# A change to a kernel

A Trainium2 kernel in raw Bass. Each change is traced through the code before it is run; then its result is given, and at the end why.

## The inputs

From the reference program:

~~~python
D_MODEL = 1024
BATCH = 1
SEQ = 512
DEPTH = 1
GRID_W = 64
CTX_LEN = 256
CTX_CHUNK = 64
N_MOD = 6
EPS = 1e-6
HG_HEADS = 8
HG_HEAD_K = 128
HG_HEAD_V = D_MODEL // HG_HEADS
HG_KEY = HG_HEADS * HG_HEAD_K
HG_VAL = HG_HEADS * HG_HEAD_V
GLA_HEADS = 4
GLA_KEY = D_MODEL // 2
GLA_VAL = D_MODEL
GLA_HEAD_K = GLA_KEY // GLA_HEADS
GLA_HEAD_V = GLA_VAL // GLA_HEADS
GLA_GATE_RANK = 16
GLA_GATE_NORMALIZER = 16.0
IN_SIZES = (HG_KEY, HG_KEY, HG_KEY, HG_VAL, HG_VAL,
            GLA_KEY, GLA_KEY, GLA_VAL, GLA_VAL, GLA_GATE_RANK, GLA_GATE_RANK,
            D_MODEL, D_MODEL)
D_IN = 3 * HG_KEY + 2 * HG_VAL + 2 * GLA_KEY + 2 * GLA_VAL + 2 * GLA_GATE_RANK + 2 * D_MODEL
PEER_HEADS = 8
PEER_N_KEYS = 128
PEER_EXPERTS = PEER_N_KEYS * PEER_N_KEYS
PEER_QUERY_DIM = 256
PEER_SUB_DIM = PEER_QUERY_DIM // 2
PEER_TOPK = 16
PEER_BLOCK = 128
DEPTH_2 = 2
N_MIXERS = 2
N_MLA = (DEPTH_2 + 1) // 2
N_SSM = DEPTH_2 // 2
MLA_HEADS = 8
QK_NOPE = 128
QK_ROPE = 64
V_DIM = 128
def setup_inputs(seed=0):
    out = dict(first_inputs(seed))
    for name, value in second_inputs(seed + 1).items():
        if name != "x":
            out[name + "_2"] = value
    return out
def setup_inputs(seed=0):
    import zlib
    import numpy as np
    out = dict(_drawn_inputs(seed))
    spreads = {}
    factors = {'ctx': 3.577,
     'c_ctx': 5.181,
     'ada_b': 3.529,
     'hgrn_norm_g': 4.296,
     'gla_gk_w': 3.053,
     'gla_gk_b': 8.0,
     'gla_norm_g': 5.169,
     'norm_ffn_g': 8.0,
     'peer_wq': 3.45,
     'peer_k1': 3.535,
     'peer_k2': 3.52,
     'peer_u': 3.854,
     'peer_v': 3.451,
     'mla_q_norm_2': 8.0,
     'mla_kv_norm_2': 8.0,
     'ssm_log_dt_2': 61.936,
     'ssm_a_re_2': 64.0,
     'ssm_a_im_2': 56.2,
     'ssm_b_re_2': 64.0,
     'ssm_b_im_2': 64.0,
     'ssm_c_re_2': 64.0,
     'ssm_c_im_2': 64.0,
     'ssm_b_glu_2': 64.0,
     'mlp_b1_2': 8.0,
     'mlp_b2_2': 6.099,
     'mod_mix_b_2': 8.0,
     'mod_ffn_b_2': 5.087,
     'ln_mix_b_2': 3.738,
     'ln_ffn_b_2': 3.894}
    for name, (base, spread) in spreads.items():
        noise = np.random.default_rng([zlib.crc32(name.encode()), seed]).standard_normal(out[name].shape)
        drawn = base * np.exp(spread * noise) if base else spread * noise
        out[name] = jnp.asarray(drawn.astype(out[name].dtype))
    for name, factor in factors.items():
        out[name] = (out[name] * factor).astype(out[name].dtype)
    return out
~~~

## The kernel

This version passes the check below. Parts that the changes do not touch are left out, as marked.

~~~python
import concourse.bass as bass
from concourse import mybir
from contextlib import ExitStack
import math
import numpy as np
F32 = mybir.dt.float32
U32 = mybir.dt.uint32
I32 = mybir.dt.int32
F32R = mybir.dt.float32r
ALU = mybir.AluOpType
ACT = mybir.ActivationFunctionType
AXX = mybir.AxisListType.X
P = 128
T = 512
TC = 256
D = 1024
KT = D // P
# ... lines 18 to 24 left out
PEER_H, NKEY, TOPK = 8, 128, 16
TT = T // P
# ... lines 27 to 44 left out
    def do(self, ins):
        self.n += 1
        ins.then_inc(self.sem, 1)
# ... lines 48 to 51 left out
    def then(self, ins):
        self.do(ins)
        self.sync()
    def loop(self, n, per, body):
        at = self.n
# ... lines 57 to 67 left out
class Phase:
# ... lines 69 to 75 left out
    def sb(self, name, shape, dt=F32):
        return self.ctx.enter_context(self.nc.sbuf_tensor(f"{self.name}_{name}", shape, dt))
    def banks(self, name, n=1):
        return self.ctx.enter_context(self.nc.psum_tensor(f"{self.name}_{name}", [P, n * 512], F32))
    def sems(self, *names):
        out = [self.nc.alloc_semaphore(f"{self.name}_{n}") for n in names]
        SPENT.extend(out)
        return out if len(out) > 1 else out[0]
# ... lines 84 to 95 left out
class Modulation:
    def __init__(self, nc, K, ph, d, first, tiles, R, vecs, ring=None, rows=None, prod=None):
        self.nc, self.K, self.d, self.first, self.tiles, self.vecs = nc, K, d, first, tiles, vecs
        V = len(vecs)
        self.ring = ph.sb("mod_ring", [P, R, D]) if ring is None else ring
        self.rows = ph.sb("c_rows", [P, V, D]) if rows is None else rows
# ... lines 102 to 106 left out
        for n, (row, _) in enumerate(self.vecs):
# ... lines 108 to 111 left out
        V = len(self.vecs)
# ... lines 113 to 120 left out
        V = len(self.vecs)
# ... lines 122 to 126 left out
    def sum(self, act, n):
        for u, (_, at) in enumerate(self.vecs):
            V = len(self.vecs)
            act.wait_ge(*((self.multiplied, n + 1) if u == V - 1 else (self.silu, n + 2)))
            self.nc.scalar.activation(self.prod[:, u, :], self.prod[:, u, :], ACT.Copy,
                                      accum_out=self.K.mod[:, bass.ds(n + at, 1)]).then_inc(self.summed, 1)
    def finish(self, eng, V_):
        V, n = len(self.vecs), self.tiles
        st = Steps(eng, self.v)
        b = VEC["mod_b"][0] + self.first
        eng.wait_ge(self.summed, V * (n + 1))
        for _, at in self.vecs:
# ... lines 139 to 142 left out
def front(nc, K, d):
    MT, BY_ROWS = 16, 6
    order = [n for pair in zip(range(BY_ROWS, 2 * BY_ROWS), range(BY_ROWS)) for n in pair] + list(range(2 * BY_ROWS, MT))
    with Phase(nc, "front") as ph:
# ... lines 147 to 152 left out
        rows = ph.sb("c_rows", [P, 2, D])
# ... lines 154 to 309 left out
NPR = T // PR
def heads_phase(nc, K, d, name, w_dram, heads, vt, gate_norm, y, scan_scale, lora=False):
# ... lines 312 to 318 left out
    with Phase(nc, name) as ph:
# ... lines 320 to 327 left out
        hp, hcp = K.hp, K.hcp
        wp = ph.sb("w_parts", [P, 2, 2, KT * P], F32R)
# ... lines 330 to 348 left out
        if lora:
# ... lines 350 to 352 left out
            flat = state[:].rearrange("p d n v -> p (d n v)")
# ... lines 354 to 360 left out
        if hg:
            po = ph.banks("o_ps")
            o_ps = [po]
        else:
            o_ps = [pkv[:, u * T:(u + 1) * T] for u in range(vt)]
        ready = K.hg_ready if hg else ph.sems(*[f"w_ready{i}" for i in range(R)])
        (w_hi, w_lo, proj_done, stored, sig_done, key_done, ln_done, z_min, z_exp, dif_done, exp_done, prep_done, tr_done, tr_stored,
         s_done, mask_done, kv_done, state_done, q_exp, q_ready, o_done, osq_done, sum_done, sum_read, rstd_done, sg_done, sg_ready,
         y_done, v, a) = ph.sems(
# ... lines 370 to 372 left out
        h_full, h_hi, h_lo, gr_in, gr_hi, gr_lo, gr_done, gr_stored, zeroed = ph.sems(
# ... lines 374 to 404 left out
        def _(pe):
# ... lines 406 to 440 left out
            def kvs(h, dr):
# ... lines 442 to 448 left out
                first = NPR - 1 if dr == 0 else 0
# ... lines 450 to 587 left out
        def _(act):
            A = nc.scalar.activation
            st = Steps(act, a)
            def high(m):
                if m < heads * NW:
                    act.wait_ge(ready[m % R], 16 * (m // R + 1))
                    A(wp[:, m % 2, 0, :], ring[m % R], ACT.Copy).then_inc(w_hi, 1)
# ... lines 595 to 616 left out
            def log_sigmoid(H, dr):
                act.wait_ge(z_min, 2 * H + dr + 1)
                st.then(A(na[:], na[:], ACT.Exp))
                A(na[:], na[:], ACT.Ln, bias=1.0).then_inc(ln_done, 1)
# ... lines 621 to 643 left out
            def squares(h):
                for u in range(vt):
# ... lines 646 to 648 left out
                    A((osq, rstd)[u][:], o_ps[u][:, 0:T], ACT.Square).then_inc(osq_done, 1)
            def root(h):
                act.wait_ge(sum_done, h + 1)
                A(rstd[:], psc[:], ACT.Ln, scale=1.0 / (P * vt), bias=EPS).then_inc(sum_read, 1)
                act.wait_ge(sum_read, h + 1)
                A(rstd[:], rstd[:], ACT.Exp, scale=-0.5).then_inc(rstd_done, 1)
            def gates(h):
# ... lines 656 to 659 left out
            if hg:
                high(0)
                for src, dst in ((K.h, hp), (K.hc, hcp)):
                    for k in range(KT):
                        act.wait_ge(h_full, (0 if dst is hp else KT) + k + 1)
# ... lines 665 to 744 left out
        def _(dve):
# ... lines 746 to 805 left out
            def query_decay(h):
                dve.wait_ge(q_exp, h + 1)
                V.tensor_tensor(q_dec[:], q_dec[:], q_sb[:].unsqueeze(1).to_broadcast([P, 2, T]), ALU.mult).then_inc(q_ready, 1)
# ... lines 809 to 825 left out
            def gates(h):
# ... lines 827 to 837 left out
            if hg:
                def modulated(n):
                    src, gain, shift = ((K.h, K.gs_mix, 0), (K.hc, K.gs_ctx, MOD_TILES))[n // KT]
                    k = n % KT
                    V.tensor_scalar(src[:, k, :], src[:, k, :], gain[:, k:k + 1], K.mod[:, shift + k:shift + k + 1], ALU.mult,
                                    ALU.add).then_inc(h_full, 1)
                def first_low(m):
                    dve.wait_ge(w_hi, m + 1)
                    V.tensor_tensor(wp[:, m, 1, :], ring[m], wp[:, m, 0, :].bitcast(F32), ALU.subtract).then_inc(w_lo, 1)
# ... lines 847 to 906 left out
def mix_out(nc, K, d, yp, merged, merged_lo, merged_hi, ring):
    SIG, BRANCH, WO = (0, 2 * KT), (KT, 3 * KT), 4 * KT
    TILES, BANKS, AHEAD, SPARE = 5 * KT, 6, 3, 28
    with Phase(nc, "mix_out") as ph:
        raw, ready = K.out_slots.raw, K.out_slots.ready
        R = WeightSlots.R
        wp = ph.sb("w_parts", [P, 4, 2, KT * P], F32R)
# ... lines 914 to 921 left out
        (x_in, w_hi, w_lo, used, y_hi, y_lo, sig_done, gated, product_done, m_full, m_hi, m_lo, x_done, sq_done, sq_added, sum_done,
         a) = ph.sems(
# ... lines 924 to 960 left out
        def _(g):
            G = nc.gpsimd
            g.dma_start(M.rows[:, 0, :], d["c_rows"][0].partition_broadcast(P)).then_inc(M.rows_in, 16)
# ... lines 964 to 1016 left out
        def _(act):
            A = nc.scalar.activation
            st = Steps(act, a)
            def high(n):
# ... lines 1021 to 1025 left out
                A(wp[:, n % 4, 0, :], raw[:, n % R, :], ACT.Copy).then_inc(w_hi, 1)
# ... lines 1027 to 1077 left out
        def _(dve):
            V = nc.vector
            def low(n):
# ... lines 1081 to 1083 left out
                V.tensor_tensor(wp[:, n % 4, 1, :], raw[:, n % R, :], wp[:, n % 4, 0, :].bitcast(F32), ALU.subtract).then_inc(w_lo, 1)
# ... lines 1085 to 1143 left out
def parts_product(nc, out, w, x, ks, start, stop, wait=None):
    for k in ks:
        if wait is not None:
            wait(k)
        for n, (a, b) in enumerate(((0, 0), (0, 1), (1, 0))):
            last = nc.tensor.matmul(out, w(a, k), x(b, k), start=start and k == ks[0] and n == 0,
                                    stop=stop and k == ks[-1] and n == 2)
    return last
# ... lines 1152 to 1159 left out
        for s in range(self.R):
            sp.dma_start(self.raw[:, s, :], w(s)).then_inc(self.ready[s], 16)
U_HEAD = 6
# ... lines 1163 to 1168 stand in the diff
        self.d, self.raw = d, raw
        self.ready = [nc.alloc_semaphore(f"peer_raw_in{i}") for i in range(self.R)]
        SPENT.extend(self.ready)
    def tile(self, p):
        if p < QU:
            h, j = divmod(p, 2 + U_HEAD)
            return self.d["peer_wq"][2 * h + j] if j < 2 else self.d["peer_u"][h * U_HEAD + j - 2]
        if p < FRONT:
            return self.d["peer_u"][p - 2 * PEER_H]
        return self.d["peer_v"][p - FRONT]
# ... lines 1179 to 1181 left out
        for p in range(self.R):
            self.load(sp, p)
def u_place(n):
# ... lines 1185 to 1206 stand in the diff
            n = math.prod(shape)
            at[0] += n
            return flat[:, at[0] - n:at[0]]
        q_sb = part(2, T).rearrange("p (s t) -> p s t", s=2)
        full = part(2, T).rearrange("p (s t) -> p s t", s=2)
        rest = part(TT, 2 * P).rearrange("p (t n) -> p t n", t=TT)
        val = part(2, TT, NK).rearrange("p (s t n) -> p s t n", s=2, t=TT)
        idx = part(2, TT, NK).bitcast(U32).rearrange("p (s t n) -> p s t n", s=2, t=TT)
        idxf = part(2, TT, NK).rearrange("p (s t n) -> p s t n", s=2, t=TT)
        cand = part(TT, NK, NK).rearrange("p (t a b) -> p t a b", t=TT, a=NK)
        pick = part(TT, NK, NK).rearrange("p (t a b) -> p t a b", t=TT, a=NK)
        top = part(TT, NK).rearrange("p (t n) -> p t n", t=TT)
        topi = part(TT, NK).bitcast(U32).rearrange("p (t n) -> p t n", t=TT)
# ... lines 1220 to 1229 stand in the diff
                       rows=flat[:, 3 * quarter:3 * quarter + D].rearrange("p (s t) -> p s t", s=1),
                       prod=flat[:, 3 * quarter + D:3 * quarter + 2 * D].rearrange("p (s t) -> p s t", s=1))
        banks = ph.banks("banks", 8)
        a_ps = banks[:, 0:2 * T]
        q_ps = banks[:, 2 * T:4 * T]
# ... lines 1235 to 1240 stand in the diff
            return banks[:, b * T:(b + 1) * T]
        e_done, h_hi, h_full, h_lo = ph.sems("e_done", "h_hi", "h_full", "h_lo")
        ORDER = list(range(1, KT)) + [0]
        (keys_in, w_hi, w_lo, v_lo, used, q_done, q_stored, s_done, s_read, a_done, gelu_done, cst, logit_done,
         exp_done, sel_done, tr_done, tr_stored, rows_done, cols_done, g_done, g_stored, weighted, p_hi, p_lo, o_done, v, passed) = ph.sems(
            "keys_in", "w_hi", "w_lo", "v_lo", "tile_used", "q_done", "q_stored", "scores_done", "scores_read", "a_done",
# ... lines 1247 to 1262 stand in the diff
            sp.dma_start(keys[:], d["peer_keys"]).then_inc(keys_in, 16)
            def store(n):
                sp.wait_ge(gelu_done, n + 1)
                sp.dma_start(acts[n], stage[:, n % 4, :]).then_inc(stored[n % 4], 16)
            def load_pair(n):
# ... lines 1268 to 1271 left out
                sp.dma_start(act_in_sb[:, n % 4, :], acts[n]).then_inc(act_in[n % 4], 16)
                sp.wait_ge(slab_out[n // 32], 16 * TT)
                sp.dma_start(gate_in_sb[:, n % 4], g_h[n]).then_inc(gate_in[n % 4], 16)
# ... lines 1275 to 1293 left out
                sp.wait_ge(v_lo, V_TILES - R + s + 1)
                sp.dma_start(ring.raw[:, s, :], d["mla_win"][s]).then_inc(K.win_in[s], 16)
        @block.gpsimd
# ... lines 1297 to 1306 stand in the diff
            for s in range(MG):
                g.dma_start(M.ring[:, s, :], d["w_mod"][48 + s]).then_inc(M.ready[s], 16)
            M.start_mul(g, nc.gpsimd)
# ... lines 1310 to 1324 left out
        def _(pe):
            def weights(p):
                return lambda a, k: wp[:, p % 2, a, k * P:(k + 1) * P]
# ... lines 1328 to 1352 left out
                    last.then_inc(s_done, 1)
            def up(n):
                p = u_place(n)
# ... lines 1356 to 1363 stand in the diff
                pe.wait_ge(cols_done, g + 1)
                if g >= 2:
                    pe.wait_ge(g_stored, g - 1)
                for t in range(G):
                    last = nc.tensor.matmul(g_ps[:, b * 1024 + t * P:b * 1024 + (t + 1) * P], rows[:, b, t, :], cols[:, b, t, :],
# ... lines 1369 to 1371 left out
            for h in range(PEER_H):
# ... lines 1373 to 1376 left out
                    query(h, 1)
                up(n)
# ... lines 1379 to 1384 stand in the diff
            n += AHEAD - 1
            pe.wait_ge(sel_done, 1)
            pe.wait_ge(q_stored, 2 * PEER_H)
            pe.wait_ge(s_read, 2 * PEER_H)
            for w in range(3):
                for t in range(TT):
                    last = nc.tensor.transpose(t_ps[:, w * T + t * P:w * T + (t + 1) * P], sel[:, w, t, :], K.ident[:])
# ... lines 1392 to 1395 left out
            for tt in range(TT):
# ... lines 1397 to 1401 left out
                for j in range(TAILS[tt]):
                    up(n)
                    n += 1
            assert n == U_TILES
            for n in range(V_TILES):
# ... lines 1407 to 1409 left out
                for k in range(KT):
                    if n == 0 and k == 2:
# ... lines 1412 to 1418 stand in the diff
                    elif k == KT - 1:
                        last.then_inc(used, 1)
            for i, k in enumerate((0, 2, 4, 6, 7)):
# ... lines 1422 to 1425 left out
                last = nc.tensor.matmul(o_ps(0), K.ones[:], K.h[:, k, :], start=i == 0, stop=i == 4)
            last.then_inc(sum_done, 1)
        @block.scalar
        def _(act):
            A = nc.scalar.activation
            def high(p):
# ... lines 1432 to 1434 left out
                A(wp[:, p % 2, 0, :], ring.raw[:, p % R, :], ACT.Copy).then_inc(w_hi, 1)
# ... lines 1436 to 1441 left out
            def up(n):
                p = u_place(n)
# ... lines 1444 to 1450 stand in the diff
                if n >= 2:
                    act.wait_ge(used, FRONT + n - 1)
                A(pp[:, n % 2, 0, :], wact[:, n % 2, :], ACT.Copy).then_inc(p_hi, 1)
            def gate(g):
                b, at = g % 2, g % groups
                act.wait_ge(g_done, g + 1)
                if g >= groups and at == 0:
                    for s in slab_out:
                        act.wait_ge(s, 16 * (g // groups))
                A(slab[:, :, at * G:(at + 1) * G].rearrange("p i t -> p t i"),
                  g_ps[:, b * 1024:b * 1024 + G * P].rearrange("p (t i) -> p t i", t=G), ACT.Copy).then_inc(g_stored, 1)
            def parts_high(i):
                k = ORDER[i]
                g, b = K.gs_ffn[:, k:k + 1], K.mod[:, 24 + k:25 + k]
                act.wait_ge(e_done, i + 1)
                A(hp[:, 0, k, :], K.h[:, k, :], ACT.Identity, scale=g, bias=b).then_inc(h_hi, 1)
# ... lines 1467 to 1477 stand in the diff
                store_q(h, 1)
                for j in range(U_HEAD):
                    up(n + j)
                n += U_HEAD
            for j in range(AHEAD - 2):
                up(n + j)
            n += AHEAD - 2
            act.wait_ge(logit_done, 1)
            A(sel[:, 2], sel[:, 2], ACT.Exp).then_inc(exp_done, 1)
            up(n)
            up(n + 1)
            n += 2
# ... lines 1490 to 1495 stand in the diff
                            act.dma_start(gates[tt][:, s * quarter:(s + 1) * quarter],
                                          flat[:, s * quarter:(s + 1) * quarter]).then_inc(slab_out[s], 16)
                    if between(g):
                        up(n)
                        n += 1
                for j in range(TAILS[tt]):
                    if n == U_TILES - 1:
# ... lines 1503 to 1524 left out
            A(K.h[:, 0, :], o_ps(0), ACT.Ln, scale=1.0 / D, bias=EPS).then_inc(root, 1)
# ... lines 1526 to 1529 left out
        def _(dve):
            V = nc.vector
            st = Steps(dve, v)
            def first_low(p):
                dve.wait_ge(w_hi, p + 1)
                V.tensor_tensor(wp[:, p, 1, :], ring.raw[:, p, :], wp[:, p, 0, :].bitcast(F32), ALU.subtract).then_inc(w_lo, 1)
# ... lines 1536 to 1540 left out
            def parts_low(i):
                k = ORDER[i]
                dve.wait_ge(h_hi, i + 1)
                dve.wait_ge(h_full, i + 1)
                V.tensor_tensor(hp[:, 1, k, :], full[:, i % 2, :], hp[:, 0, k, :].bitcast(F32), ALU.subtract).then_inc(h_lo, 1)
# ... lines 1546 to 1556 left out
            def top16(src, values, indices, n):
# ... lines 1558 to 1564 left out
                for t in range(TT):
                    st.do(V.max(values[:, t, 8:16], rest[:, t, 0:n]))
                st.sync(passed)
# ... lines 1568 to 1573 stand in the diff
                    dve.wait_ge(s_done, 2 * h + s + 1)
                    dve.sem_inc(passed, 1)
                    top16(lambda t: s_ps[:, s * T + t * P:s * T + (t + 1) * P], val[:, s], idx[:, s], P)
                    V.tensor_copy(idxf[:, s], idx[:, s]).then_inc(s_read, 1)
                st.then(V.tensor_tensor(cand[:], val[:, 0].unsqueeze(3).to_broadcast([P, TT, NK, NK]),
                                        val[:, 1].unsqueeze(2).to_broadcast([P, TT, NK, NK]), ALU.add))
                dve.sem_inc(passed, 1)
                top16(lambda t: cand[:, t].rearrange("p a b -> p (a b)"), top, topi, NK * NK)
                last = V.tensor_tensor(sel[:, 2, :, at], top, top[:, :, 0:1].to_broadcast([P, TT, NK]), ALU.subtract)
                if h == PEER_H - 1:
# ... lines 1584 to 1586 left out
                st.then(V.tensor_copy(rc, rc_u))
                for s in range(2):
                    st.then(V.tensor_tensor(pick, rc[:, s].unsqueeze(3).to_broadcast([P, TT, NK, NK]),
# ... lines 1590 to 1616 stand in the diff
                if n == 0:
                    dve.wait_ge(slab_out[1], 16 * TT)
                if n >= 2:
                    dve.wait_ge(p_lo, n - 1)
                V.tensor_tensor(wact[:, n % 2, :], act_in_sb[:, n % 4, :], gate_in_sb[:, n % 4].rearrange("p b t -> p (b t)"),
                                ALU.mult).then_inc(weighted, 1)
            def act_low(n):
                dve.wait_ge(p_hi, n + 1)
                V.tensor_tensor(pp[:, n % 2, 1, :], wact[:, n % 2, :], pp[:, n % 2, 0, :].bitcast(F32), ALU.subtract).then_inc(p_lo, 1)
            def low(n):
                p = FRONT + n
                dve.wait_ge(w_hi, p + 1)
                V.tensor_tensor(wp[:, p % 2, 1, :], ring.raw[:, p % R, :], wp[:, p % 2, 0, :].bitcast(F32), ALU.subtract).then_inc(v_lo, 1)
# ... lines 1630 to 1639 left out
            for k in range(KT):
                dve.wait_ge(o_done, k + 1)
                V.scalar_tensor_tensor(out=K.x[:, k, :], in0=o_ps(k), scalar=K.mod[:, 40 + k:41 + k],
                                       in1=K.x[:, k, :], op0=ALU.mult, op1=ALU.add).then_inc(x_done, 1)
            dve.wait_ge(M.v, 1)
            for s in range(4):
                st.do(V.tensor_scalar(K.ops[:, s, :], K.mod[:, 48 + 24 * s + 8:48 + 24 * s + 24], 1.0, None, ALU.add))
            st.sync()
def lay_out_peer(w):
    u = w["peer_u"][0].reshape(NKEY, NKEY, KT, P)
    return {
# ... lines 1651 to 1656 stand in the diff
    so, sf, sn = 2 * l, 2 * l + 1, 2 * l + 2
    last_ln = out is not None
    HT = FF // P // 2
# ... lines 1660 to 1664 left out
    TILES = NEXT + (0 if last_ln else KT)
# ... lines 1666 to 1668 left out
    BANKS, AHEAD, GROUP, SPARE = 6, 3, 3, 28
# ... lines 1670 to 1673 left out
    with Phase(nc, f"ffn{l}") as ph:
# ... lines 1675 to 1677 left out
        wp = ph.sb("w_parts", [P, 4, 2, KT * P], F32R)
# ... lines 1679 to 1686 left out
        bias = ph.sb("bias", [P, 2, KT])
# ... lines 1688 to 1693 left out
        (w_hi, w_lo, used, src_hi, src_lo, act_read, dve_read, hid, scaled, small, g) = ph.sems(
            "w_hi", "w_lo", "tile_used", "src_hi", "src_lo", "act_read", "dve_read", "hidden_lo", "x_scaled", "small", "g")
        (half_done, half_sum, shift_ready, cent, sq_done, sq_added, rest_done, sum_done, sq_sum, dsq_done, delta_ready, var_done,
         rstd_ready, z_done, e_done, h_hi, h_full, h_lo, x_new, v, a) = ph.sems(
            "half_done", "half_sum", "shift_ready", "centered", "sq_done", "sq_added", "rest_done", "sum_done",
            "sq_sum", "dsq_done", "delta_ready", "var_done", "rstd_ready", "z_done", "e_done", "h_hi", "h_full", "h_lo", "x_new", "v", "a")
        stored = ph.sems("stored")
        if S is not None:
            prm_in, angles_ready, functions_done = ph.sems("prm_in", "angles_ready", "functions_done")
# ... lines 1703 to 1752 left out
        def _(pe):
            M = nc.tensor.matmul
            def product(m, n, src, chunk=0, chunks=1, wait=None, between=None):
# ... lines 1756 to 1799 left out
            for k in range(GLU):
                product(k, k, hp, wait=source_ready if k == 0 else None)
            for k in range(KT):
                product(OUT + k, OUT + k, hidden if l else hp, wait=gated_ready if l and k == 0 else None,
                        between=(lambda: half_mean(0)) if k == 4 else None)
            statistics(0)
            for h in range(2):
# ... lines 1807 to 1810 left out
                for k in range(KT):
                    for c in range(2):
                        product(W2[h] + 2 * k + c, N_DOWN[h] + k, hidden, c, 2,
                                wait=None if k else (lambda kk: pe.wait_ge(hid, h * HT + kk + 1)),
                                between=(lambda: half_mean(1)) if h and k == 4 and c == 0 else None)
# ... lines 1816 to 1864 left out
        def _(act):
            A = nc.scalar.activation
            st = Steps(act, a)
            def high(m):
# ... lines 1869 to 1873 left out
                A(wp[:, m % 4, 0, :], raw[:, m % R, :], ACT.Copy).then_inc(w_hi, 1)
# ... lines 1875 to 1879 left out
            def half_mean(j):
                act.wait_ge(half_sum, j + 1)
                A(shift[:], s1[:], ACT.Copy, scale=2.0 / D).then_inc(shift_ready, 1)
            def statistics(j):
                act.wait_ge(sum_done, j + 1)
                A(rest[:], s1[:], ACT.Copy, scale=1.0 / D).then_inc(delta_ready, 1)
# ... lines 1886 to 1890 left out
            def normalized(j, parts):
                if j == 0:
                    act.wait_ge(small, 1)
                for k in range(KT):
                    act.wait_ge(e_done, j * KT + k + 1)
                    A(parts[:, 0, k, :], K.h[:, k, :], ACT.Identity, scale=gain[:, j, k:k + 1], bias=bias[:, j, k:k + 1]).then_inc(h_hi, 1)
                    if k >= 2:
                        act.wait_ge(h_lo, j * KT + k - 1)
                    A(buf[:, k % 2, :], K.h[:, k, :], ACT.Identity, scale=gain[:, j, k:k + 1], bias=bias[:, j, k:k + 1]).then_inc(h_full, 1)
            def relu(h, i):
# ... lines 1901 to 1904 left out
                A(buf[:, i % 2, :], bank(n), ACT.Relu, bias=K.vec[:, b1 + h * HT + i:b1 + h * HT + i + 1]).then_inc(act_read, 1)
            def sigmoid(k):
# ... lines 1907 to 1910 left out
                A(buf[:, k % 2, :], bank(k), ACT.Sigmoid, bias=K.vec[:, bg:bg + 1]).then_inc(act_read, 1)
            def parts_of_source(ks):
                for k in ks:
                    A(hp[:, 0, k, :], K.h[:, k, :], ACT.Copy).then_inc(src_hi, 1)
# ... lines 1915 to 1962 left out
            for h in range(2):
# ... lines 1964 to 1978 left out
                for k in range(KT):
                    high(W2[h] + 2 * k + AHEAD)
                    if h == 0:
# ... lines 1982 to 1986 left out
                        A(sq[:, k % 2, :], K.x[:, k, :], ACT.Identity, scale=ALPHA, bias=gb2[:, k:k + 1]).then_inc(scaled, 1)
# ... lines 1988 to 1999 left out
            if last_ln:
                for k in range(KT):
                    act.wait_ge(e_done, KT + k + 1)
                    A(K.x[:, k, :], K.h[:, k, :], ACT.Identity, scale=gains[1][0][:, k:k + 1], bias=gains[1][1][:, k:k + 1]).then_inc(x_new, 1)
# ... lines 2004 to 2008 left out
        def _(dve):
            V = nc.vector
            st = Steps(dve, v)
            def low(m):
# ... lines 2013 to 2015 left out
                V.tensor_tensor(wp[:, m % 4, 1, :], raw[:, m % R, :], wp[:, m % 4, 0, :].bitcast(F32), ALU.subtract).then_inc(w_lo, 1)
            def residual_tile(j, k):
# ... lines 2018 to 2021 left out
                gate = K.ops[:, (so, sf)[j], 8 + k:9 + k]
# ... lines 2023 to 2028 left out
                else:
                    V.scalar_tensor_tensor(out=xk, in0=acc(bank(n)), scalar=gate, in1=xk, op0=ALU.mult, op1=ALU.add).then_inc(dve_read, 1)
# ... lines 2031 to 2048 left out
            def statistics(j):
# ... lines 2050 to 2053 left out
                V.scalar_tensor_tensor(out=rstd[:], in0=s2[:], scalar=1.0 / D, in1=rstd[:], op0=ALU.mult, op1=ALU.subtract).then_inc(var_done, 1)
# ... lines 2055 to 2067 left out
            def normalized(j, parts):
                scale(j, 0)
                for k in range(KT):
# ... lines 2071 to 2073 left out
                    dve.wait_ge(h_full, j * KT + k + 1)
# ... lines 2075 to 2155 left out
            def parts_of_source(ks):
                for k in ks:
                    dve.wait_ge(src_hi, k + 1)
                    V.tensor_tensor(hp[:, 1, k, :], K.h[:, k, :], hp[:, 0, k, :].bitcast(F32), ALU.subtract).then_inc(src_lo, 1)
# ... lines 2160 to 2237 left out
    K.slots.ahead = not last_ln
# ... lines 2239 to 2247 left out
        st.then(V.scalar_tensor_tensor(out=ang, in0=n, scalar=-c, in1=ang, op0=ALU.mult, op1=ALU.add))
# ... lines 2249 to 2251 left out
    st.then(V.scalar_tensor_tensor(out=out, in0=n, scalar=-TWO_PI, in1=out, op0=ALU.mult, op1=ALU.add))
    st.then(V.tensor_scalar(out, out, PI_IN, -PI_IN, ALU.min, ALU.max))
QN = 192 ** -0.5
def mla(nc, K, d, hp):
    H, U, W = 8, 8 * TT, 2 * 256 + 128 + 128
    ZT = 5
    with Phase(nc, "mla") as ph:
# ... lines 2259 to 2271 left out
        wp = ph.sb("w_parts", [P, 2, 2, W], F32R)
# ... lines 2273 to 2281 left out
        banks = ph.banks("banks", 8)
        zw_first = ph.sems("z_w_first_lo")
        (small, zw_hi, zw_lo, e_done, h_hi, h_full, h_lo, z_done, pos_in, ang_done, trig_done, rope_done, sq_done, sum_done, rstd_ready,
         lat_full, lat_hi, lat_lo, kpe_done, cst, g, v, a) = ph.sems(
            "small", "z_w_hi", "z_w_lo", "e_done", "h_hi", "h_full", "h_lo", "z_done", "pos_in", "angle_done", "trig_done", "rope_done",
            "sq_done", "sum_done", "rstd_ready", "latent_full", "latent_hi", "latent_lo", "kpe_done", "consts", "g", "v", "a")
        wt_in = ph.sems("wt_in0", "wt_in1")
        (wt_hi, wt_lo, p_done, q_stored, qp_stored, s_done, masked, max_done, exp_done, prob_done, t_done, t_stored, o_done, o_hi, o_stored) = ph.sems(
# ... lines 2290 to 2334 left out
        def _(pe):
# ... lines 2336 to 2393 left out
            def weights(n):
                qt = n % TT
                pe.wait_ge(prob_done, n + 1)
                if n:
                    pe.wait_ge(t_stored, n)
                for k in range(qt + 1):
                    last = nc.tensor.transpose(tr[:, k * P:(k + 1) * P], prob[:, n % 3, k * P:(k + 1) * P], K.ident[:])
                last.then_inc(t_done, 1)
# ... lines 2402 to 2435 left out
        def _(act):
# ... lines 2437 to 2441 left out
            def normalized(k):
                act.wait_ge(e_done, k + 1)
                shift = K.mod[:, 48 + k:49 + k]
                A(hp[:, 0, k, :], K.x[:, k, :], ACT.Identity, scale=gain[:, k:k + 1], bias=shift).then_inc(h_hi, 1)
                if k >= 2:
                    act.wait_ge(h_lo, k - 1)
                A(buf[:, k % 2, :], K.x[:, k, :], ACT.Identity, scale=gain[:, k:k + 1], bias=shift).then_inc(h_full, 1)
            def wt_high(h):
# ... lines 2450 to 2452 left out
                A(wp[:, h % 2, 0, :], wts[:, h % 2, :], ACT.Copy).then_inc(wt_hi, 1)
# ... lines 2454 to 2462 left out
            def exp(n):
                w = (n % TT + 1) * P
                act.wait_ge(max_done, n + 1)
                A(prob[:, n % 3, 0:w], prob[:, n % 3, 0:w], ACT.Exp, scale=QN, bias=stat[:, n % 3, 1:2],
                  accum_out=sm[:, n % 3, :]).then_inc(exp_done, 1)
# ... lines 2468 to 2473 left out
            def store_out(h):
                act.wait_ge(o_done, TT * (h + 1))
                A(hp[:, 0, h, :], op[h % 2], ACT.Copy).then_inc(o_hi, 1)
# ... lines 2477 to 2610 left out
    K.slots.ahead = True
# ... lines 2612 to 2635 left out
    S = Consts()
    S.cp = table("s_cp", [P, 2, NST, SL + 1, 16])
    S.bp = table("s_bp", [P, 2, NST, SL, 16])
    S.cb = table("s_cb", [P, 2, NST, LB])
    S.ca = table("s_ca", [P, 2, NST, LA])
    S.a = table("s_a", [P, 2, NST])
    S.mag = table("s_mag", [P, NST])
    S.du = table("s_du", [P, NST])
    S.steps = table("s_steps", [P, LB])
# ... lines 2645 to 2896 left out
def build(nc, d, out):
    SPENT.clear()
    with ExitStack() as ctx:
        K = Consts()
        K.nc = nc
# ... lines 2902 to 2906 left out
        K.x = keep(ctx, "x", [P, KT, T])
        K.h = keep(ctx, "h", [P, KT, T])
        K.vec = keep(ctx, "vec", [P, NVEC])
        K.mod = keep(ctx, "modv", [P, MOD_TILES + 16])
        K.ops = keep(ctx, "ops", [P, 4, 16])
        K.gs_mix = keep(ctx, "gs_mix", [P, KT])
        K.gs_ctx = keep(ctx, "gs_ctx", [P, KT])
        K.gs_ffn = keep(ctx, "gs_ffn", [P, KT])
        K.ones = keep(ctx, "ones", [P, P])
        K.ident = keep(ctx, "ident", [P, P])
        K.lb = keep(ctx, "lb", [P, 16])
        K.oml = keep(ctx, "oml", [P, 16])
# ... lines 2919 to 2921 left out
        K.win_in = [nc.alloc_semaphore(f"mla_win_in{s}") for s in range(WeightSlots.R)]
# ... lines 2923 to 2949 left out
        with nc.sbuf_tensor("h_parts0", [P, 2, KT, T], F32R) as hp:
# ... lines 2951 to 2956 left out
        with nc.sbuf_tensor("h_parts1", [P, 2, KT, T], F32R) as hp:
# ... lines 2958 to 2963 left out
def lay_out(inp):
# ... lines 2965 to 2969 left out
    order = {
# ... lines 2971 to 2979 left out
        "inv_freq": np.tile(inv, 4).reshape(P, 1),
# ... lines 2981 to 2989 left out
    at = np.cumsum([0, 1024, 1024, 1024, 1024, 1024, 512, 512, 1024, 1024, 16, 16, 1024, 1024])
    hq, ff, fb, hi, hg, gq, gk, gv, gg, _, _, mh, mg = [wi[:, at[i]:at[i + 1]] for i in range(13)]
# ... lines 2992 to 3014 left out
~~~

## The check

Each version is built for the chip and then run in the instruction-level simulator with its race detector on. The run must end, and the outputs must be finite and agree with the reference within bounds. A version can fail by a data race, a semaphore race, a deadlock, NaN or inf, wrong values, a read of memory that it has not written, or a refusal by the build. The simulator fills memory that was never written with NaN and refuses most reads of bytes that still belong to an earlier tile. The race detector takes semaphore waits and drains, with what follows from them, as order. Queue order serves between TensorE's matmuls and transposes, except in the row-tile case below; on another engine it does not order a compute instruction's write after an earlier compute instruction's read, whatever the distance. It also counts as data races, when nothing orders them, two engines on one PSUM bank and 32-partition quadrant, reads included; two matmuls from different row tiles of one tiling mode into one bank and quadrant; and two Pool instructions in which different Q7 cores both read or both write the same 16 partitions, the cores being counted from each operand's start partition. A wait on an engine's compute instruction covers its earlier compute instructions. Most reads of SBUF or PSUM bytes last written under another tensor's name are refused, padding included.

## Change 1, to the kernel above

~~~diff
--- before.py
+++ after.py
@@ -1163,6 +1163,9 @@
 QU = PEER_H * (2 + U_HEAD)
 U_TILES = V_TILES = NKEY
 FRONT = 2 * PEER_H + U_TILES
+FEW = 64
+DENSE = T - FEW
+PT = DENSE // TT
 class PeerRing:
     R = 4
     def __init__(self, nc, raw, d):
@@ -1185,22 +1188,44 @@
     return n // U_HEAD * (2 + U_HEAD) + 2 + n % U_HEAD if n < PEER_H * U_HEAD else n + 2 * PEER_H
 def peer(nc, K, d, ring, hp):
     NK, G, R = TOPK, 8, PeerRing.R
-    groups = P // G
-    gates = nc.dram_tensor("peer_gates", (TT, P, NKEY * P), F32, kind="Internal").ap()
-    acts = nc.dram_tensor("peer_acts", (U_TILES, P, T), F32, kind="Internal").ap()
-    g_h = gates.rearrange("b p (i t) -> i p b t", t=P)
+    groups = PT // G
+    gates = nc.dram_tensor("peer_gates", (TT, P, NKEY * PT), F32, kind="Internal").ap()
+    acts = nc.dram_tensor("peer_acts", (U_TILES, P, DENSE), F32, kind="Internal").ap()
+    g_h = gates.rearrange("b p (i t) -> i p b t", t=PT)
+    HALF = TOPK // 2
+    CALLS = PEER_H * HALF
+    OWN, EXTRA = 4, 4
+    u_rows = d["peer_u_rows"]
+    v_rows = d["peer_v"].rearrange("j i d -> (j i) d")
     with Phase(nc, "peer") as ph:
         ph.sb("h_parts_memory", [P, 2, KT, T], F32R)
         wp = ph.sb("w_parts", [P, 2, 2, KT * P], F32R)
-        pp = ph.sb("act_parts", [P, 2, 2, T], F32R)
-        slab = ph.sb("slab", [P, NKEY, P])
+        pp = ph.sb("act_parts", [P, 2, 2, DENSE], F32R)
+        slab = ph.sb("slab", [P, NKEY, PT])
         sel = ph.sb("sel", [P, 3, TT, P])
         selt = ph.sb("selt", [P, 3, T])
         cols = ph.sb("cols", [P, 2, G, NKEY])
         iota = ph.sb("iota", [P, NKEY])
         keys = ph.sb("keys", [P, 2, NKEY])
-        stage = K.h[:, 0:4, :]
-        rows = K.h[:, 4:8, :].rearrange("p (b x) t -> p b (x t)", b=2).rearrange("p b (g i) -> p b g i", g=G)
+        few_rows = ph.sb("few_rows", [P, OWN, D])
+        few_idx = ph.sb("few_idx", [P, PEER_H, TOPK], U32)
+        few_dot = ph.sb("few_dot", [P, CALLS])
+        few_act = ph.sb("few_act", [P, CALLS])
+        few_gate = ph.sb("few_gate", [P, PEER_H, HALF])
+        few_w = ph.sb("few_w", [P, CALLS])
+        fold = ph.sb("fold", [P, FEW])
+        stage = K.h[:, 0:4, 0:DENSE]
+        rows_flat = K.h[:, 4:8, :].rearrange("p (b x) t -> p b (x t)", b=2)
+        rows = rows_flat.rearrange("p b (g i) -> p b g i", g=G)
+        def few_slot(c):
+            j = c % 8 if c < 7 * 8 else c % OWN
+            if j < OWN:
+                return few_rows[:, j, :]
+            return cols[:, j - OWN].rearrange("p g i -> p (g i)") if j < OWN + 2 else rows_flat[:, j - OWN - 2, :]
+        def few_landed(c):
+            if c < 7 * 8:
+                return few_in[c % 8], 16 * (c // 8 + 1)
+            return few_in[c % OWN], 16 * (7 + (c - 7 * 8) // OWN + 1)
         flat = slab[:].rearrange("p i t -> p (i t)")
         at = [0]
         def part(*shape):
@@ -1220,10 +1245,11 @@
         rc_u = part(2, TT, NK).bitcast(U32).rearrange("p (s t n) -> p s t n", s=2, t=TT)
         rc = part(2, TT, NK).rearrange("p (s t n) -> p s t n", s=2, t=TT)
         total = part(2, TT * PEER_H).rearrange("p (s t) -> p s t", s=2)
-        quarter = NKEY // 4 * P
+        few_x = part(KT, 2, FEW).rearrange("p (k r t) -> p k r t", k=KT, r=2)
+        quarter = NKEY // 4 * PT
         act_in_sb = flat[:, 0:quarter // 2].rearrange("p (s t) -> p s t", s=4)
         gate_in_sb = flat[:, quarter // 2:quarter].rearrange("p (s b t) -> p s b t", s=4, b=TT)
-        wact = flat[:, quarter:quarter + 2 * T].rearrange("p (s t) -> p s t", s=2)
+        wact = flat[:, quarter:quarter + 2 * DENSE].rearrange("p (s t) -> p s t", s=2)
         MG = 3
         M = Modulation(nc, K, ph, d, 48, 4 * 24, MG, [(2, 48)],
                        ring=flat[:, 2 * quarter:2 * quarter + MG * D].rearrange("p (s t) -> p s t", s=MG),
@@ -1235,6 +1261,7 @@
         s_ps = banks[:, 4 * T:6 * T]
         t_ps = banks[:, 2 * T:5 * T]
         g_ps = banks[:, 2 * T:6 * T]
+        few_ps = banks[:, 6 * T:8 * T]
         first_banks = (6, 7, 2, 3, 4, 5, 0, 1)
         def o_ps(k):
             b = first_banks[k]
@@ -1247,16 +1274,19 @@
             "gelu_done", "consts", "logit_done", "exp_done", "sel_done", "trans_done", "trans_stored", "rows_done", "cols_done",
             "g_done", "g_stored", "weighted", "act_hi", "act_lo", "o_done", "v", "passed")
         x_done, sq_done, paired, sum_done, root = ph.sems("x_done", "sq_done", "squares_paired", "sum_done", "root")
+        few_x_done, few_x_turned, few_idx_done, few_idx_in, few_dotted, few_act_done, few_gate_in, few_added, few_copied = ph.sems(
+            "few_x_done", "few_x_turned", "few_idx_done", "few_idx_in", "few_dotted", "few_act_done", "few_gate_in", "few_added", "few_copied")
+        few_in = ph.sems(*[f"few_in{i}" for i in range(OWN + EXTRA)])
         stored = ph.sems(*[f"act_stored{i}" for i in range(4)])
         slab_out = ph.sems(*[f"slab_out{i}" for i in range(4)])
         act_in = ph.sems(*[f"act_in{i}" for i in range(4)])
         gate_in = ph.sems(*[f"gate_in{i}" for i in range(4)])
         block = ph.block()
         EARLY = PEER_H * U_HEAD
-        AHEAD = 5
-        TAILS = (8, 8, 8, 11)
+        AHEAD = 7
+        TAILS = (8, 8, 8, 9)
         def between(g):
-            return g % 8 in (0, 1, 3, 4, 6)
+            return g % 7 in (0, 1, 3, 4, 6)
         assert EARLY + AHEAD + sum(TAILS) + TT * sum(between(g) for g in range(groups)) == U_TILES
         @block.sync
         def _(sp):
@@ -1297,10 +1327,59 @@
         def _(g):
             nc.gpsimd.iota(iota[:], [[1, NKEY]], base=0, channel_multiplier=0,
                            allow_small_or_imprecise_dtypes=True).then_inc(cst, 1)
+            def spread_idx(h):
+                g.wait_ge(few_idx_done, h + 1)
+                g.dma_start(few_idx[FEW:P, h, 0:HALF], few_idx[0:FEW, h, HALF:TOPK]).then_inc(few_idx_in, 16)
+            def spread_gates():
+                g.wait_ge(sel_done, 1)
+                gate = sel[0:FEW, 2, 0, :].rearrange("p (h k) -> p h k", k=TOPK)
+                g.dma_start(few_gate[FEW:P], gate[:, :, HALF:TOPK]).then_inc(few_gate_in, 16)
+            def fetch_up(c):
+                h, j = divmod(c, HALF)
+                if j == 0:
+                    g.wait_ge(few_idx_in, 16 * (h + 1))
+                if c == 0:
+                    g.wait_ge(h_full, KT)
+                    g.wait_ge(few_x_done, KT)
+                if c >= 8:
+                    g.wait_ge(few_dotted, c - (8 if c < 7 * 8 + OWN else OWN) + 1)
+                nc.gpsimd.indirect_dma_start(few_slot(c), None, u_rows,
+                                             bass.IndirectOffsetOnAxis(ap=few_idx[:, h, j:j + 1], axis=0)).then_inc(few_landed(c)[0], 16)
+            def fetch_down(c):
+                h, j = divmod(c, HALF)
+                if c < OWN:
+                    g.wait_ge(few_dotted, CALLS - OWN + c + 1)
+                else:
+                    g.wait_ge(few_added, c - OWN + 1)
+                nc.gpsimd.indirect_dma_start(few_slot(CALLS + c), None, v_rows,
+                                             bass.IndirectOffsetOnAxis(ap=few_idx[:, h, j:j + 1], axis=0)).then_inc(few_landed(CALLS + c)[0], 16)
             for p in range(2, FRONT):
                 g.wait_ge(w_hi, p + 1)
                 nc.gpsimd.tensor_tensor(wp[:, p % 2, 1, :], ring.raw[:, p % R, :], wp[:, p % 2, 0, :].bitcast(F32),
                                         ALU.subtract).then_inc(w_lo, 1)
+                h, at = divmod(p - 12, 8)
+                if 0 <= h < PEER_H and at == 0:
+                    spread_idx(h)
+                if 0 <= h < PEER_H - 1 and 2 <= at < 6:
+                    fetch_up(8 * h + 2 * (at - 2))
+                    fetch_up(8 * h + 2 * (at - 2) + 1)
+                if p == 70:
+                    for c in range(7 * 8, 7 * 8 + OWN):
+                        fetch_up(c)
+                if p == 75:
+                    for c in range(7 * 8 + OWN, CALLS):
+                        fetch_up(c)
+                if p == 76:
+                    spread_gates()
+                for tt in range(TT):
+                    tail = 2 * PEER_H + EARLY + AHEAD + sum(TAILS[:tt]) + (tt + 1) * sum(between(g) for g in range(groups))
+                    if p == tail - 2:
+                        for c in range(16 * tt, 16 * tt + OWN):
+                            fetch_down(c)
+                    if 1 <= p - tail < 7:
+                        c = 16 * tt + OWN + 2 * (p - tail - 1)
+                        fetch_down(c)
+                        fetch_down(c + 1)
             g.wait_ge(slab_out[2], 16 * TT)
             g.wait_ge(slab_out[3], 16 * TT)
             g.dma_start(M.rows[:, 0, :], d["c_rows"][2].partition_broadcast(P)).then_inc(M.rows_in, 16)
@@ -1356,8 +1435,13 @@
                 pe.wait_ge(w_lo, p + 1)
                 if n >= 2:
                     pe.wait_ge(gelu_done, n - 1)
-                parts_product(nc, a_ps[:, n % 2 * T:(n % 2 + 1) * T], weights(p), lambda a, k: hp[:, a, k, :], range(KT), True,
+                parts_product(nc, a_ps[:, n % 2 * T:n % 2 * T + DENSE], weights(p), lambda a, k: hp[:, a, k, FEW:T], range(KT), True,
                               True).then_inc(used, 1)
+            def turn_few():
+                pe.wait_ge(few_x_done, KT)
+                for k in range(KT):
+                    last = nc.tensor.transpose(few_ps[:, k * P:(k + 1) * P], few_x[:, k].rearrange("p r t -> p (r t)"), K.ident[:])
+                last.then_inc(few_x_turned, 1)
             def gate(g):
                 b = g % 2
                 pe.wait_ge(rows_done, g + 1)
@@ -1379,6 +1463,8 @@
                 scores(h)
                 for j in range(1, U_HEAD):
                     up(n + j)
+                if h == 0:
+                    turn_few()
                 n += U_HEAD
             for j in range(AHEAD - 1):
                 up(n + j)
@@ -1412,7 +1498,11 @@
                         pe.wait_ge(g_stored, TT * groups)
                     if n == 0 and k == 6:
                         pe.wait_ge(gelu_done, U_TILES)
-                    last = parts_product(nc, o_ps(k), lambda a, _: wp[:, p % 2, a, k * P:(k + 1) * P], lambda a, _: pp[:, n % 2, a, :],
+                    if n == 0:
+                        if k == 0:
+                            pe.wait_ge(few_copied, 2)
+                        nc.tensor.matmul(o_ps(k)[:, 0:FEW], few_rows[:, 0, k * P:(k + 1) * P], fold[:], start=True, stop=True)
+                    last = parts_product(nc, o_ps(k)[:, FEW:T], lambda a, _: wp[:, p % 2, a, k * P:(k + 1) * P], lambda a, _: pp[:, n % 2, a, :],
                                          (0,), n == 0, n == V_TILES - 1)
                     if n == V_TILES - 1:
                         last.then_inc(o_done, 1)
@@ -1444,7 +1534,7 @@
                 act.wait_ge(used, p + 1)
                 if n >= 4:
                     act.wait_ge(stored[n % 4], 16 * (n // 4))
-                A(stage[:, n % 4, :], a_ps[:, n % 2 * T:(n % 2 + 1) * T], ACT.Gelu).then_inc(gelu_done, 1)
+                A(stage[:, n % 4, :], a_ps[:, n % 2 * T:n % 2 * T + DENSE], ACT.Gelu).then_inc(gelu_done, 1)
                 high(p + 2)
             def act_high(n):
                 act.wait_ge(weighted, n + 1)
@@ -1467,11 +1557,16 @@
                 if i >= 2:
                     act.wait_ge(h_lo, i - 1)
                 A(full[:, i % 2, :], K.h[:, k, :], ACT.Identity, scale=g, bias=b).then_inc(h_full, 1)
+            def few_rows_of(k):
+                A(few_x[:, k], K.h[:, k, 0:FEW].unsqueeze(1).to_broadcast([P, 2, FEW]), ACT.Identity, scale=K.gs_ffn[:, k:k + 1],
+                  bias=K.mod[:, 24 + k:25 + k]).then_inc(few_x_done, 1)
             high(0)
             parts_high(0)
             high(1)
             for i in range(1, KT):
                 parts_high(i)
+            for k in range(KT):
+                few_rows_of(k)
             n = 0
             for h in range(PEER_H):
                 store_q(h, 0)
@@ -1490,6 +1585,9 @@
             for tt in range(TT):
                 for g in range(groups):
                     gate(tt * groups + g)
+                    if tt == 0 and g == 9:
+                        act.wait_ge(few_dotted, CALLS)
+                        A(few_act[:], few_dot[:], ACT.Gelu).then_inc(few_act_done, 1)
                     if g == groups - 1:
                         act.wait_ge(g_stored, (tt + 1) * groups)
                         for s in range(4):
@@ -1568,6 +1666,27 @@
                 for t in range(TT):
                     st.do(V.max_index(indices[:, t, 8:16], values[:, t, 8:16], rest[:, t, 0:n]))
                 st.sync()
+            def few_dots(cs):
+                for c in cs:
+                    if c == 0:
+                        dve.wait_ge(few_x_turned, 1)
+                    dve.wait_ge(*few_landed(c))
+                    V.scalar_tensor_tensor(out=few_slot(c), in0=few_slot(c), scalar=1.0, in1=few_ps, op0=ALU.mult, op1=ALU.mult,
+                                           accum_out=few_dot[:, c:c + 1]).then_inc(few_dotted, 1)
+            def few_add(cs):
+                for c in cs:
+                    dve.wait_ge(*few_landed(CALLS + c))
+                    w = few_w[:, c:c + 1]
+                    if c:
+                        dve.wait_ge(few_added, c)
+                        V.scalar_tensor_tensor(out=few_ps, in0=few_slot(CALLS + c), scalar=w, in1=few_ps, op0=ALU.mult,
+                                               op1=ALU.add).then_inc(few_added, 1)
+                    else:
+                        V.tensor_scalar(few_ps, few_slot(CALLS + c), w, None, ALU.mult).then_inc(few_added, 1)
+            def few_weights():
+                dve.wait_ge(few_gate_in, 16)
+                dve.wait_ge(few_act_done, 1)
+                st.then(V.tensor_tensor(few_w[:], few_act[:], few_gate[:].rearrange("p h j -> p (h j)"), ALU.mult))
             def head(h):
                 at = slice(h * NK, (h + 1) * NK)
                 for s in range(2):
@@ -1590,27 +1709,47 @@
                                             iota[:, 0:NK].unsqueeze(1).unsqueeze(1).to_broadcast([P, TT, NK, NK]), ALU.is_equal))
                     st.then(V.tensor_tensor(pick, pick, idxf[:, s].unsqueeze(2).to_broadcast([P, TT, NK, NK]), ALU.mult))
                     st.then(V.tensor_reduce(sel[:, s, :, at], pick, AXX, ALU.add))
+                V.scalar_tensor_tensor(out=few_idx[0:FEW, h, :], in0=sel[0:FEW, 1, 0, at], scalar=float(NKEY), in1=sel[0:FEW, 0, 0, at],
+                                       op0=ALU.mult, op1=ALU.add).then_inc(few_idx_done, 1)
+            V.tensor_tensor(fold[:], K.ident[:, 0:FEW], K.ident[:, FEW:P], ALU.add).then_inc(few_copied, 1)
             for h in range(PEER_H):
                 head(h)
+                if h:
+                    few_dots(range(8 * (h - 1), 8 * h))
             dve.wait_ge(exp_done, 1)
             e = sel[:, 2].rearrange("p t (h k) -> p (t h) k", k=NK)
             st.then(V.tensor_reduce(total[:, 0, :], e, AXX, ALU.add))
             st.then(V.reciprocal(total[:, 1, :], total[:, 0, :]))
             V.tensor_tensor(e, e, total[:, 1, :].unsqueeze(2).to_broadcast([P, TT * PEER_H, NK]), ALU.mult).then_inc(sel_done, 1)
+            dve.wait_ge(sel_done, 1)
+            st.do(V.tensor_copy(few_gate[0:FEW], sel[0:FEW, 2, 0, :].rearrange("p (h k) -> p h k", k=NK)[:, :, 0:HALF]))
             for w in range(3):
                 dve.wait_ge(tr_done, w + 1)
                 V.tensor_copy(selt[:, w, :], t_ps[:, w * T:(w + 1) * T]).then_inc(tr_stored, 1)
             dve.wait_ge(tr_stored, 3)
-            for g in range(TT * groups):
+            def one_hot(g):
                 b = g % 2
                 if g >= 2:
                     dve.wait_ge(g_done, g - 1)
+                first = FEW + g * G
                 V.tensor_tensor(rows[:, b], iota[:].unsqueeze(1).to_broadcast([P, G, NKEY]),
-                                selt[:, 0, g * G:(g + 1) * G].unsqueeze(2).to_broadcast([P, G, NKEY]), ALU.is_equal).then_inc(rows_done, 1)
+                                selt[:, 0, first:first + G].unsqueeze(2).to_broadcast([P, G, NKEY]), ALU.is_equal).then_inc(rows_done, 1)
                 for t in range(G):
-                    one = slice(g * G + t, g * G + t + 1)
+                    one = slice(first + t, first + t + 1)
                     last = V.tensor_scalar(cols[:, b, t, :], iota[:], selt[:, 1, one], selt[:, 2, one], ALU.is_equal, ALU.mult)
                 last.then_inc(cols_done, 1)
+            for tt in range(TT):
+                for g in range(groups):
+                    one_hot(tt * groups + g)
+                    if tt == 0 and g == 3:
+                        few_dots(range(7 * 8, 7 * 8 + OWN))
+                    if tt == 0 and g == 8:
+                        few_dots(range(7 * 8 + OWN, CALLS))
+                    if tt == 0 and g == 11:
+                        few_weights()
+                few_add(range(16 * tt, 16 * tt + 16))
+            dve.wait_ge(few_added, CALLS)
+            V.tensor_copy(few_rows[:, 0, :], few_ps).then_inc(few_copied, 1)
             def weigh(n):
                 dve.wait_ge(act_in[n % 4], 16 * (n // 4 + 1))
                 dve.wait_ge(gate_in[n % 4], 16 * (n // 4 + 1))
@@ -1651,6 +1790,7 @@
         "peer_keys": np.ascontiguousarray(np.stack([w["peer_k1"][0].T, w["peer_k2"][0].T], 1)),
         "peer_wq": _tiles(w["peer_wq"][0]),
         "peer_u": np.ascontiguousarray(u.transpose(1, 3, 2, 0)).reshape(NKEY, P, D),
+        "peer_u_rows": np.ascontiguousarray(w["peer_u"][0].reshape(NKEY, NKEY, D).transpose(1, 0, 2)).reshape(NKEY * NKEY, D),
         "peer_v": np.ascontiguousarray(w["peer_v"][0].reshape(NKEY, NKEY, D).transpose(1, 0, 2)),
     }
 def ffn(nc, K, d, l, hp, out=None, S=None):
~~~

### Trace

1. Hunks in order.
- Constants: `FEW=64`, `DENSE=448`, `PT=112`.
- `peer` tensors: `gates`, `acts`, `pp`, `slab` and `stage` shrink; `few_rows`, `few_idx`, `few_dot`, `few_act`, `few_gate`, `few_w` and `fold` are new; `few_slot` also lends `cols` and `rows_flat`.
- `few_x` is a part of the slab; `quarter`=3584; `wact` shrinks.
- `few_ps` is banks 6 and 7; nine semaphores and eight `few_in` are added; `AHEAD`=7, new `TAILS` and `between`.
- Pool: index spread, gathers, gate spread.
- PE: 448 columns, `turn_few`, a fold matmul at n=0.
- ACT: 448-column Gelu, `few_rows_of`, one extra Gelu.
- DVE: dots, adds, weights, `few_idx`, `fold`, shifted `one_hot`.
- `lay_out_peer`: `peer_u_rows`.

2. Counts. `groups`=112/8=14. `between` is true five times in seven, so 10 per tt and 40 in all. 48+7+33+40=128, so the assert holds. The last `first` is 64+55*8=504, ending at 512. `act_in_sb` is 4*448=1792=`quarter//2`; `gate_in_sb` is 4*4*112=1792. `wact` ends at 4480, under 7168. The M ring ends at 10240 before 10752, and `prod` ends at 12800 of 14336. All fit.

3. Meaning. `few_idx` = 128*sel1+sel0. `peer_u_rows` and `peer_v` both have row j*128+i, with j picked by `cols` (sel1) and i by `rows` (sel0). Partition 64+t takes experts 8..15 of token t, for index and gate alike. `fold` adds partitions t and t+64. The transpose of `few_x[:, k]` puts feature k*128+p in column k*128+p, which is the row order. The values agree.

4. Does ACT write `stage` over `K.h` still being read by `few_rows_of`? `up(0)` on ACT waits `used`. PE at p=2 waits `w_lo`, and Pool waits `w_hi` 3. Only `high(0)` and `high(1)` precede `few_rows_of`, so the third `w_hi` comes from a later ACT instruction and covers those reads. For the gathers into `K.h[:, 4:8]`, `fetch_up(0)` waits `h_full` 8 and `few_x_done` 8. Closed.

5. Gather slots. For c=8, slot 0 waits `few_dotted` 1. For c=56, slot 0 (last c=48) waits 49. For c=60, slot 0 (last c=56) waits 57. Landed values on `few_in[0]`: c=48 gives 112, c=56 gives 128, c=60 gives 144; down call 0 is c=64, giving 16*(7+2+1)=160 after `few_dotted` 61. Down call 4 waits `few_added` 1. Every reissue follows the consumer of the previous landing, so no two gathers share a semaphore in flight. `few_idx_in` is awaited at j=0 before the next spread. No false satisfaction is available.

6. Does `one_hot(0)` overwrite `rows_flat`, which dot 54 read on the same engine, with nothing ordering them? Dots 48..55 are issued before the `sel_done` instruction, and `dve.wait_ge(sel_done, 1)` follows; that wait covers the earlier DVE instructions.

7. `few_ps` hazards. `few_add(0)` writes over data the last dots read. `fetch_down(0)` proves only 61 dots. `few_weights` at g=11 waits `few_act_done`, which ACT raises after `few_dotted` 64, so all dots are covered. Later adds each wait `few_added` c. The final copy waits 64, and also covers c=60's read of `few_rows` slot 0.
The `few_gate[0:FEW]` copy is a `st.do` without sync; is its reader ordered? The `tr_stored` wait comes from later DVE copies and covers it. The DMA half waits 16.

8. Banks 6 and 7. `a_ps` is 0-1, `q_ps` 2-3, `s_ps` 4-5, `t_ps` 2-4, `g_ps` 2-5; only `o_ps(0)` and `o_ps(1)` return to 6 and 7. PE waits `few_copied` 2 at n=0, k=0, after the copy out; `fold` supplied the first increment, so `fold` is written too. `few_x_turned` covers the transposes before the first dot.

9. Fold columns 0:64 and the dense columns 64:512 share a bank. By the Trainium skill's PSUM page, `first_mm` clears the bank's written bits and not its data. Fold is one matmul with start and stop, finished before the dense start, and nothing accumulates onto 0:64 later. The values survive.

10. Deadlock, head stage. Dots of batch h-1 follow `head(h)` on DVE and need gathers up to Pool p=8h+9. That needs `w_hi` from ACT's up at p=8h+7, and so PE's last up of head h. PE needs `w_lo` there, and Pool issues it before its gather. The gathers at p=8h+6 wait on batch h-2 dots, which precede `head(h)` on DVE. `spread_idx(7)` at p=68 needs `head(7)`, whose scores need tiles near p=60. No cycle.

11. Deadlock, gate stage. In tt=0 the ups after gates 0,1,3,4,6,7,8,10,11,13 are p=71..80. Pool at p=75 waits for dots 56..59, issued after `one_hot(3)`, which needs `g_done` 2, hence tiles only to about 72. Dots 60..63 at g=8 follow that. ACT's Gelu at g=9 waits them, and DVE needs it only at g=11. The gate spread at p=76 needs `w_hi` 77, from p=74.
First tail: `tail`=16+48+7+10=81; down gathers come at 79 and 82..87. DVE sits in `few_add(0..15)` while PE, ACT and Pool run tail tiles 81..88, which need no new one-hots. For tt=3, `tail`=135 and gathers reach p=141 of 143, served by ACT's up at 139. ACT's branch at `n == U_TILES - 1` is left out, but it comes after that point. All drain.

12. Slab reuse. `few_x` is read by PE's transposes early. ACT's first slab write waits `g_done` from a later PE instruction, so it is ordered.

13. Legality. The dot takes one PSUM input and one SBUF input; the Trainium skill allows VectorE at most one tensor from PSUM, and 4-byte writes there. Pool and DMA never touch `few_ps`. The operands of DVE's `few_idx` instruction all start at partition 0. `at` inside the Pool function is local, so `part` keeps its own list.

14. Space. New tiles 16384+512+5*256=18176 B; saved 1024+8192; net +8960 B. The phase's own printed tiles come to 153856 B; with `K.x`, `K.h` and a four-slot ring, 203008 B of about 212992 B. The small constants are a few KiB, but `NVEC` and the left-out allocations prevent a full total. The semaphore total cannot be formed either.

15. Weighing. No fault was found. The riskiest new access is `few_add(0)` writing `few_ps` after the final dots; `dve.wait_ge(few_act_done, 1)` in `few_weights` closes it. What remains is unseen space and semaphore budget. The forecast is a pass.

Verdict before the run: it passes the check (chance of passing: 77 in 100).

### Result

The version passed the check. It also gave the right result on a Trainium2 chip.

## Why change 1 passed

A near version failed with a data race:

~~~text
RaceCondition: Single-core race (core 0)
READ(h) without proper synchronization with prior op WRITE(h) which is Activation instruction #652, but this READ is only synchronized with Activation instructions through #649.
Prior Instruction I-18681 : ACT Activation wait:S[peer_tile_used]>=3 out=[dt.float32@h_set:[[4096, 128], [1, 448]]] in=[dt.float32@peer_banks_set:[[4096, 128], [1, 448]], 0, 1, 0] func=ActivationFunctionType.Gelu  update:S[peer_gelu_done]++1
[cut]
~~~

From that version to this one:

~~~diff
--- before.py
+++ after.py
@@ -1566,4 +1566,6 @@
             for i in range(1, KT):
                 parts_high(i)
+            for k in range(KT):
+                few_rows_of(k)
             n = 0
             for h in range(PEER_H):
@@ -1571,7 +1573,4 @@
                 store_q(h, 1)
                 for j in range(U_HEAD):
-                    if h == 0 and j == 1:
-                        for k in range(KT):
-                            few_rows_of(k)
                     up(n + j)
                 n += U_HEAD
~~~

The riskiest new access is the read in `few_rows_of(k)`. It reads `K.h[:, k, 0:FEW]`, while `stage = K.h[:, 0:4, 0:DENSE]` gives the same bytes to the Gelu outputs. The passing version issues all eight reads straight after `parts_high`, before any `up`, so they meet the intact `K.h`.

Queue order alone would not protect them from the later Gelu, by the check's stated rule. `act.wait_ge(used, p + 1)` does: `up(0)` is p=2, PE's product waits `w_lo` 3, Pool waits `w_hi` 3, and that third increment comes from an ACT instruction after `few_rows_of`, since only `high(0)` and `high(1)` precede it. The wait therefore covers the reads.

The near version issued `few_rows_of` at `h == 0 and j == 1`, after `up(0)`. Its message names the write: a Gelu waiting `peer_tile_used` >= 3, 448 columns wide, into `h`, which is `up(0)` filling slot 0. The reader is not named in the printed part. The diff moves only the `few_rows_of` calls, and `up(0)` is the only `up` issued before them, writing slot 0, so the reader is `few_rows_of(0)`, ordered only through #649 against #652. The order itself was wrong: with waits added it would have read Gelu output in place of `K.h` (not run). The deciding rule, same-engine order not sufficing, comes from the check and the message.

The trace in hindsight. The forecast was right. Step 4 decided it: it asked about exactly the `stage` overlap that broke the near version and closed it through `used`, `w_lo` and the third `w_hi`. Step 15 named `few_add(0)` as the riskiest access, while the near version broke at the overlap of step 4.

Recounted and holding: 128 up tiles, landed values 112, 128, 144 and 160, tails 81 and 135, net growth 8960 B, phase tiles 153856 B. Step 14 left the space and semaphore totals open because allocations are left out; the successful build and run settle both. Steps 10 and 11 partly rest on left-out bodies such as `store_q`; the run ended, so no deadlock occurred. Step 4 takes `high(2)` to follow `few_rows_of`, though the line issuing it is left out.

To carry over. When a change adds a late reader of a buffer that a phase reuses as staging, check that every read is issued before the first staging write, and that this write is ordered after the reads, for example by a wait that depends on a compute instruction their engine issued after them.
